# A change to a kernel

A Trainium2 kernel in raw Bass. Each change is traced through the code before it is run; then its result is given, and at the end why.

## The inputs

From the reference program:

~~~python
D_MODEL = 1024
BATCH = 1
SEQ = 512
DEPTH = 2
GRID_W = 64
CTX_LEN = 256
EPS = 1e-6
F32 = jnp.float32
N_EVEN = (DEPTH + 1) // 2
N_ODD = DEPTH // 2
SSD_HEADS = 16
SSD_HEAD_DIM = 64
SSD_INNER = SSD_HEADS * SSD_HEAD_DIM
SSD_GROUPS = 2
SSD_R = SSD_HEADS // SSD_GROUPS
SSD_STATE = 128
SSD_BC = SSD_GROUPS * SSD_STATE
SSD_CHUNK = 128
DT_MIN = 1e-3
DT_MAX = 1e-1
MLSTM_HEADS = 4
MLSTM_QK_DIM = 128
MLSTM_V_DIM = 256
MLSTM_QK = MLSTM_HEADS * MLSTM_QK_DIM
MLSTM_INNER = MLSTM_HEADS * MLSTM_V_DIM
MLSTM_CHUNK = 128
CONV_K = 3
CONV_CH = SSD_INNER + 2 * SSD_BC + 2 * MLSTM_QK
CONV_SPLITS = (SSD_INNER, SSD_BC, SSD_BC, MLSTM_QK, MLSTM_QK)
EVEN_SPLITS = (CONV_CH, SSD_INNER, MLSTM_INNER, MLSTM_INNER, 2 * SSD_HEADS, 2 * MLSTM_HEADS, 2 * MLSTM_HEADS)
EVEN_PROJ = sum(EVEN_SPLITS)
EVEN_MIX = SSD_INNER + MLSTM_INNER
ATT_HEAD_DIM = 64
SWA_HEADS = 8
SWA_KV_HEADS = 2
DENSE_HEADS = 8
DENSE_KV_HEADS = 2
WINDOW = 128
BLOCK = 128
ROPE_THETA = 10000.0
N_GROUPS = 4
~~~

The reference program's inputs, by name, type and shape:

~~~text
x: float32 [1, 512, 1024]
c: float32 [1, 1024]
ctx: float32 [1, 256, 1024]
c_ctx: float32 [1024]
ada_w: float32 [2, 1024, 6144]
ada_b: float32 [2, 6144]
norm1_w: float32 [2, 1024]
norm2_w: float32 [2, 1024]
ev_w_in: float32 [1, 1024, 5680]
ev_conv_w: float32 [1, 3, 2560]
ev_conv_b: float32 [1, 2560]
ev_dt_bias: float32 [1, 2, 16]
ev_a_log: float32 [1, 2, 16]
ev_d_skip: float32 [1, 16]
ev_ssd_norm_w: float32 [1, 1024]
ev_ig_bias: float32 [1, 2, 4]
ev_fg_bias: float32 [1, 2, 4]
ev_mlstm_norm_w: float32 [1, 1024]
ev_w_out: float32 [1, 2048, 1024]
od_w_in: float32 [1, 1024, 1536]
od_sink: float32 [1, 8]
od_q_norm_w: float32 [1, 64]
od_k_norm_w: float32 [1, 64]
od_w_out: float32 [1, 1024, 1024]
moe_w_group: float32 [2, 1024, 4]
moe_w_expert: float32 [2, 1024, 16]
moe_w_gate: float32 [2, 4, 4, 1024, 256]
moe_w_up: float32 [2, 4, 4, 1024, 256]
moe_w_down: float32 [2, 4, 4, 256, 1024]
final_norm_w: float32 [1024]
~~~

## The kernel

This version passes the check below. Parts that the changes do not touch are left out, as marked.

~~~python
from contextlib import ExitStack
import numpy as np
import concourse.bass as bass
from concourse import mybir
from concourse.alu_op_type import AluOpType as ALU
F32 = mybir.dt.float32
BF16 = mybir.dt.bfloat16
I32 = mybir.dt.int32
ACT = mybir.ActivationFunctionType
AX = mybir.AxisListType
P = 128
D = 1024
KD = D // P
# ... lines 14 to 19 left out
BANK = 512
SSD_HEADS, SSD_P, SSD_GROUPS, SSD_STATE = 16, 64, 2, 128
ML_HEADS, ML_QK, ML_V = 4, 128, 256
# ... lines 23 to 47 left out
def load_router(kit, sp, layer):
    for cols, name in ((slice(0, 4), "moe_w_group"), (slice(4, 20), "moe_w_expert")):
        sp.dma_start(kit.wr[:, :, cols], kit.A[name][layer].rearrange("(k p) n -> p k n", p=P)).then_inc(kit.wr_loaded, 16)
class Kit:
# ... lines 52 to 54 left out
        self.consts = self.keep("consts", [P, NCONST])
# ... lines 56 to 64 left out
    def retire(self, prefix, kept=()):
        done = [s for n, s in zip(self.names, self.sems) if n.startswith(prefix) and s not in kept]
        left = [(n, s) for n, s in zip(self.names, self.sems) if s not in done]
        self.names, self.sems = [n for n, _s in left], [s for _n, s in left]
        self.nc.clear_and_free_semaphores(done)
    def dram(self, name, shape, dt=F32):
        return self.nc.dram_tensor(name, shape, dt).ap()
    def keep(self, name, shape, dt=F32):
        return self.stack.enter_context(self.nc.sbuf_tensor(name, shape, dt))
def phase_front(kit):
    nc, A, consts, aT = kit.nc, kit.A, kit.consts, kit.aT
    with ExitStack() as st:
        sb = lambda n, s, d=F32: st.enter_context(nc.sbuf_tensor(f"fr_{n}", s, d))
        ps = lambda n, s: st.enter_context(nc.psum_tensor(f"fr_{n}", s, F32))
# ... lines 79 to 87 left out
        S = lambda n: kit.sem("fr_" + n)
# ... lines 89 to 116 left out
        def _(act):
# ... lines 118 to 137 left out
            def normalise(T):
# ... lines 139 to 141 left out
                nc.scalar.activation(xn[:, T, :], x[:, T, :], ACT.Copy, scale=rs[:, T:T + 1]).then_inc(xn_act, 1)
            def take(T):
                act.wait_ge(x_turned, T + 1)
                nc.scalar.copy(aT[:, 0:KD // 2, T * P:(T + 1) * P], ps_x[T % 2][:, 0:KD // 2, :]).then_inc(act_out, 1)
# ... lines 146 to 155 left out
        def _(dve):
# ... lines 157 to 160 left out
            def square(T):
# ... lines 162 to 166 left out
                V.tensor_reduce(ss[:, T:T + 1], junk2[:, :], AX.X, ALU.add).then_inc(ss_dve, 1)
# ... lines 168 to 226 left out
        last = nc.tensor.matmul(out[32 * j:32 * j + 32, :], ccol[:, k, :], w[:, j * BANK:(j + 1) * BANK],
                                start=(k == 0), stop=(k == KD - 1))
# ... lines 229 to 260 left out
    kit.w_tail = scope.enter_context(kit.nc.sbuf_tensor("ie_w_tail", [P, KD, TAILW], F32))
    kit.mixed = scope.enter_context(kit.nc.sbuf_tensor("ie_mixed", [P, 3 * KH * TH], F32))
    high = kit.room[:, GATE_COLS * TOK:]
    kit.w_conv = [high[:, h * KD * 2 * P:(h + 1) * KD * 2 * P].rearrange("p (k n) -> p k n", k=KD) for h in range(2)]
    kit.ada_acc1 = high[:, 2 * KD * 2 * P:2 * KD * 2 * P + ADA_W]
    kit.tail_clear, kit.tail_loaded = kit.sem("ie_tail_clear"), kit.sem("ie_tail_loaded")
    kit.w_loaded = [kit.sem(f"ie_w_loaded{h}") for h in range(2)]
# ... lines 268 to 275 left out
    kit.clear_first, kit.load_first = clear_first, load_first
def phase_in_even(kit):
    nc, A, consts, aT, pcol = kit.nc, kit.A, kit.consts, kit.aT, kit.pcol
# ... lines 279 to 294 left out
    with ExitStack() as st:
        sb = lambda n, s, d=F32: st.enter_context(nc.sbuf_tensor(f"ie_{n}", s, d))
# ... lines 297 to 334 left out
        S = lambda n: kit.sem("ie_" + n)
# ... lines 336 to 353 left out
        kit.z_stored = z_stored = [S(f"z_stored{s}") for s in range(4)]
        kit.z_all = 16 * ZBLOCKS
# ... lines 356 to 487 left out
        def _(sp):
            small = [(sc["bias"][:, :], A["ev_dt_bias"].rearrange("a d h -> (a d h)")), (sc["alog"][:, :], A["ev_a_log"].rearrange("a d h -> (a d h)")),
# ... lines 490 to 495 left out
            for q in range(2, PAIRS):
# ... lines 497 to 499 left out
                for s in range(4):
                    sp.dma_start(y_rows[:, at[i - 1]:at[i], 4 * h + s, :], zeros.unsqueeze(1).to_broadcast([P, at[i] - at[i - 1], BANK // 4])).then_inc(y_cleared, 16)
# ... lines 502 to 736 left out
        def _(act):
            def soft(n0, n1, asked):
# ... lines 739 to 741 left out
                for dst, src, func, scale in steps[n0:n1]:
                    nc.scalar.activation(dst[:, :], src[:, :], func, scale=scale).then_inc(act_gave, 1)
            for k in BY_ACT:
                for cond, a, b in ((1, 0, CTX), (0, CTX, TOK)):
                    scale, bias = scale_of(cond, k)
                    last = nc.scalar.activation(aT[:, k, a:b], aT[:, k, a:b], ACT.Identity, scale=scale, bias=bias)
                last.then_inc(aT_act, 1)
            def x1(q):
# ... lines 750 to 762 left out
                nc.scalar.copy(dst, region(q, 0)).then_inc(x1_taken, 1)
# ... lines 764 to 822 left out
        def _(dve):
# ... lines 824 to 826 left out
            for k in range(KD):
                if k not in BY_ACT:
                    for cond, a, b in ((1, 0, CTX), (0, CTX, TOK)):
                        scale, bias = scale_of(cond, k)
# ... lines 831 to 992 left out
    after = kit.room5[:, 2 * (NT + 1) * D:RING * SLOT]
    kit.room, kit.beside = after[:, 0:20 * TOK], after[:, 20 * TOK:20 * TOK + 2 * BANK]
# ... lines 995 to 1003 left out
    kit.rc_tiles = {n: [] for n, _shape in shapes}
# ... lines 1005 to 1007 left out
    kit.rc_loaded = {n: [kit.sem(f"rc_{n}_loaded{d}") for d in range(2)] for n in kit.rc_tiles}
# ... lines 1009 to 1018 left out
def phase_recurrent(kit):
    nc, consts = kit.nc, kit.consts
    HD, MV = SSD_HEADS * SSD_P, ML_HEADS * ML_V
# ... lines 1022 to 1030 left out
    with ExitStack() as st:
        sb = lambda n, s: st.enter_context(nc.sbuf_tensor(f"rc_{n}", s, F32))
        two = lambda n, s: [sb(f"{n}{d}", s) for d in range(2)]
        ps = lambda n, s: st.enter_context(nc.psum_tensor(f"rc_{n}", s, F32))
# ... lines 1035 to 1042 left out
        ps_a, ps_n, ps_s = ps("ps_a", [P, HD]), ps("ps_n", [P, ML_HEADS, BANK]), ps("ps_s", [P, 2 * BANK])
        across = lambda a, n: ps_s[:, a:a + n * P].rearrange("p (g l) -> p g l", l=P)
        qk, cb, cbm = across(0, ML_HEADS), across(BANK, SSD_GROUPS), across(BANK + SSD_GROUPS * P, SSD_GROUPS)
        S = lambda n: kit.sem("rc_" + n)
# ... lines 1047 to 1055 left out
        y_last, kit.wr_loaded = S("y_last"), S("wr_loaded")
        first_skip, first_gated, first_squared, first_mean, first_root = (
            S(n) for n in ("first_skip", "first_gated", "first_squared", "first_mean", "first_root"))
        kit.first_loaded = first_loaded = S("first_loaded")
# ... lines 1060 to 1113 left out
        def _(pool):
# ... lines 1115 to 1158 left out
            def add_skip():
                heads = kit.xs[:, :].rearrange("p (h x) -> p h x", x=SSD_P)
                pool.wait_ge(first_loaded, 64)
                G.tensor_tensor(heads, heads, kit.dsk[:, :].unsqueeze(2).to_broadcast([P, SSD_HEADS, SSD_P]), ALU.mult).then_inc(first_skip, 1)
# ... lines 1163 to 1184 left out
        def _(act):
            ACTV = nc.scalar.activation
            ACTV(neg[:, :, :], kit.tokM[:, :, 0:NML], ACT.Copy, scale=-1.0).then_inc(neg_ready, 1)
            def decays_m(n):
# ... lines 1189 to 1196 left out
                ACTV(pt[d][:, :, :], pt[d][:, :, :], ACT.Exp, scale=-1.0).then_inc(pexp_ready, 1)
# ... lines 1198 to 1203 left out
            def decays_s(n):
                d = n % 2
                act.wait_ge(relu_done, 2 * n + 2)
                ACTV(mt[d][:, :, :], mt[d][:, :, :], ACT.Exp, scale=-1.0).then_inc(exp_ready, 1)
# ... lines 1208 to 1308 left out
        def _(dve):
# ... lines 1310 to 1312 left out
            def mask_scores(n):
# ... lines 1314 to 1316 left out
                TT(cbm, cb, mask.unsqueeze(1).to_broadcast([P, SSD_GROUPS, P]), ALU.mult).then_inc(cbm_ready, 1)
                STT(qk, qk, float(ML_QK) ** -0.5, mask.unsqueeze(1).to_broadcast([P, ML_HEADS, P]), ALU.mult, ALU.mult).then_inc(cbm_ready, 1)
# ... lines 1319 to 1330 left out
            def take_yoff(n):
# ... lines 1332 to 1335 left out
                TT(heads(y_place(n)), heads(ps_a[:, :]), kit.tokS[:, T, 64 + 16 * d:80 + 16 * d].unsqueeze(2).to_broadcast([P, SSD_HEADS, SSD_P]),
                   ALU.mult).then_inc(yoff_taken, 1)
            def invert(n):
                d, T = STEPS[n]
                dve.wait_ge(num_ready, n + 1)
                TT(den[d][:, :], ps_n[:, :, ML_V], kit.tokM[:, T, 96 + 4 * d:100 + 4 * d], ALU.max).then_inc(den_ready, 1)
# ... lines 1342 to 1410 left out
def phase_out(kit, layer, sources, w_out, K, h_out):
    nc, A, consts = kit.nc, kit.A, kit.consts
    even = layer == 0
# ... lines 1414 to 1418 left out
    count = len(tiles)
    PIECE = 2
    begin_weights(kit, layer)
    with ExitStack() as st:
        sb = lambda n, s, d=F32: st.enter_context(nc.sbuf_tensor(f"po{layer}_{n}", s, d))
        ps = lambda n, s: st.enter_context(nc.psum_tensor(f"po{layer}_{n}", s, F32))
        w = kit.room5[:, 2 * (NT + 1) * D:RING * SLOT].rearrange("p (k d) -> p k d", d=D) if even else None
# ... lines 1426 to 1428 left out
        yT = [sb(f"yT{j}", [P, K, P]) for j in range(2)] if even else None
        n1 = sb("n1", [P, D])
        tT = kit.yacc[:, NT, :].rearrange("p (k q) -> p k q", q=P) if even else sb("tT", [P, KD, P])
        junk = sb("junk", [P, D])
        junk2 = kit.hacc[:, NT, :] if even else junk
        ss, rs = sb("ss", [P, 8]), sb("rs", [P, 8])
        s2, r2 = sb("s2", [P, 2]), sb("r2", [P, count])
        wr, wr_loaded = kit.wr, kit.wr_loaded
# ... lines 1437 to 1451 stand in the diff
        in_loaded, in_free, h_loaded = S("in_loaded"), S("in_free"), [S(f"h_loaded{j}") for j in range(2)]
        skip_ready, yg_ready, squared, ss_ready, rs_half, rs_ready, mix_ready = (
            S(n) for n in ("skip_ready", "yg_ready", "squared", "ss_ready", "rs_half", "rs_ready", "mix_ready"))
        turned, yT_act, yT_dve, y_ready, gated, h_ready, sq_ready, r2_half, r2_ready, tm_ready, t_ready = (
            S(n) for n in ("turned", "yT_act", "yT_dve", "y_ready", "gated", "h_ready", "sq_ready", "r2_half", "r2_ready", "tm_ready", "t_ready"))
# ... lines 1457 to 1462 stand in the diff
        block = st.enter_context(nc.Block(no_gpsimd_drain=True))
        def rows_here(eng, n):
# ... lines 1465 to 1471 left out
        def _(sp):
            if even:
                w_view = w_out.rearrange("(k p) n -> p k n", p=P)
            def load_in(n):
                T = tiles[n][3]
                rows_T = slice(T * P, (T + 1) * P)
                if even:
# ... lines 1479 to 1489 left out
            def early_rows(n):
                sp.wait_ge(t_stored[n % 2], n // 2 * 16 + 16)
                load_early(kit, sp, layer, n)
            if even:
# ... lines 1494 to 1496 left out
            for n in range(1, count):
                if n + 1 < count:
                    load_in(n + 1)
                load_h(n)
                if not even:
                    for piece in range(3 * (n - 1), 3 * n):
                        load_early(kit, sp, layer, piece)
                elif n >= 2:
                    early_rows(n - 2)
            if even:
                early_rows(count - 2)
        @block.gpsimd
        def _(pool):
# ... lines 1510 to 1517 left out
            def load_table():
                if even:
# ... lines 1520 to 1523 left out
            def prepare(n):
                rows_here(pool, n)
                G.tensor_tensor(xs[:, :].rearrange("p (h x) -> p h x", x=SSD_P), xs[:, :].rearrange("p (h x) -> p h x", x=SSD_P),
                                dsk[:, :].unsqueeze(2).to_broadcast([P, SSD_HEADS, SSD_P]), ALU.mult).then_inc(skip_ready, 1)
                pool.wait_ge(skip_ready, n * 2 - 1)
                G.tensor_tensor(yrow(n), yrow(n), xs[:, :], ALU.add).then_inc(skip_ready, 1)
            def store(n):
# ... lines 1531 to 1534 left out
                if n >= 2:
                    pool.wait_ge(t_stored[n % 2], n // 2 * 16)
                pool.dma_start(kit.t[rows_T, :], yrow(n)).then_inc(t_stored[n % 2], 16)
            if even:
                prepare(1)
            load_table()
            for done in (("ie_", "rc_") if even else ("io_", "at_")):
                kit.retire(done, (kit.wr_loaded, kit.first_loaded))
            for n in range(count):
                if even and n + 2 < count:
                    prepare(n + 2)
                store(n)
            if even:
                pool.wait_ge(tab_loaded, 32)
            for j in range(2):
                pool.wait_ge(h_stored[j], 16 * (count // 2))
        @block.scalar
        def _(act):
# ... lines 1553 to 1571 left out
            def take_turned(n):
                act.wait_ge(turned, n + 1)
                nc.scalar.copy(yT[n % 2][:, 0:K // 2, :], ps_t[:, 0:K // 2, :]).then_inc(yT_act, 1)
# ... lines 1575 to 1582 stand in the diff
                    act.wait_ge(sq_ready, n)
                ACTV(junk2[:, :], h[n % 2][:, :], ACT.Square, accum_out=s2[:, 0:1]).then_inc(sq_ready, 1)
            def root(n):
                act.wait_ge(r2_half, n + 1)
                nc.scalar.sqrt(r2[:, n:n + 1], s2[:, 1:2]).then_inc(r2_ready, 1)
            if even:
                take_turned(0)
                for k in range(K // 2):
                    if k % PIECE == 0:
                        act.wait_ge(w_loaded[k // PIECE], 16)
                    ACTV(w[:, k, :], w[:, k, :], ACT.Copy, scale=kit.pcol[:, COL_SSD + k:COL_SSD + k + 1]).then_inc(w_act, 1)
                prepare(1)
# ... lines 1595 to 1610 stand in the diff
            TT, TS, STT = V.tensor_tensor, V.tensor_scalar, V.scalar_tensor_tensor
            ch = Chain(dve, chain_v)
            def prepare(n):
# ... lines 1614 to 1617 left out
                scale(n, ss)
            def scale(n, sums):
# ... lines 1620 to 1632 left out
            def take_turned(n):
                dve.wait_ge(turned, n + 1)
                V.tensor_copy(yT[n % 2][:, K // 2:K, :], ps_t[:, K // 2:K, :]).then_inc(yT_dve, 1)
# ... lines 1636 to 1648 left out
            def norm(n):
                s = tiles[n][2]
                if n == 0 or tiles[n - 1][2] != s:
                    dve.wait_ge(mod_loaded[s], 48 if s == 0 else 32)
                    STT(sc2[s][:, :], sc2[s][:, :], 1.0, w2[:, :], ALU.add, ALU.mult).then_inc(s2_ready[s], 1)
                dve.wait_ge(sq_ready, n + 1)
                ch(TS(s2[:, 0:1], s2[:, 0:1], 1.0 / D, EPS, ALU.mult, ALU.add))
                V.reciprocal(s2[:, 1:2], s2[:, 0:1]).then_inc(r2_half, 1)
                dve.wait_ge(r2_ready, n + 1)
                dve.wait_ge(s2_ready[s], 1)
                STT(n1[:, :], h[n % 2][:, :], r2[:, n:n + 1], sc2[s][:, :], ALU.mult, ALU.mult).then_inc(tm_ready, 1)
                dve.wait_ge(tm_ready, n + 1)
                TT(yrow(n).rearrange("p (k q) -> p k q", q=P), n1[:, :].rearrange("p (q k) -> p k q", q=P),
                   sh2[s][:, :].rearrange("p (q k) -> p k q", q=P), ALU.add).then_inc(t_ready, 1)
            def fold_router():
                dve.wait_ge(cols_turned, 1)
# ... lines 1665 to 1676 stand in the diff
                ch(V.tensor_copy(shift[:, :, :].rearrange("p s n -> p (s n)"), ps_r[:, BANK - 20 * len(sources):BANK]))
                dve.sem_inc(cols_out, 1)
            def take_logits(n):
                s = tiles[n][2]
                dve.wait_ge(logits_done, n + 1)
                dve.wait_ge(r2_ready, n + 1)
                STT(kit.logits[:, n, :], ps_r[:, 0:20], r2[:, n:n + 1], shift[:, s, :], ALU.mult, ALU.add).then_inc(logits_out, 1)
            if even:
# ... lines 1685 to 1692 left out
            for n in range(count):
                if even and n + 1 < count:
                    take_turned(n + 1)
# ... lines 1696 to 1716 stand in the diff
        def _(pe):
            def turn(n):
                pe.wait_ge(mix_ready, n + 1)
                if n >= 3:
                    pe.wait_ge(tT_ready, n - 2)
                for k in range(K):
                    rows = yrow(n) if k < KD else hrow(n)
                    last = nc.tensor.transpose(ps_t[:, k, :], rows[:, k % KD * P:(k % KD + 1) * P], consts[:, 0:P])
                last.then_inc(turned, 1)
            def product(n, c):
                if even and c == 0:
# ... lines 1728 to 1731 left out
                for k in range(K):
                    if n == 0 and c == 0:
                        pe.wait_ge(kit.ow_loaded[k], 32)
                    last = nc.tensor.matmul(ps_y[:, c * BANK:(c + 1) * BANK], yT[n % 2][:, k, :] if even else kit.oT[:, k, n * P:(n + 1) * P], (w[:, k] if even else kit.ow[k])[:, c * BANK:(c + 1) * BANK],
# ... lines 1736 to 1750 left out
            def turn_t(n):
                pe.wait_ge(h_ready, 2 * n + 2)
                if even and n + 1 < count:
                    pe.wait_ge(yT_act, min(n + 3, count))
                    pe.wait_ge(yT_dve, min(n + 3, count))
                elif n and n + 1 < count:
                    pe.wait_ge(tT_ready, n)
                for k in range(KD):
                    last = nc.tensor.transpose(ps_t[:, KD + k, :], h[n % 2][:, k * P:(k + 1) * P], consts[:, 0:P])
                last.then_inc(t_turned, 1)
            def turn_columns():
                pe.wait_ge(cols_loaded, 16 * NV)
                nc.tensor.transpose(ps_r[:, 32:32 + NV * KD], vec[:, :], consts[0:NV * KD, 0:NV * KD]).then_inc(cols_turned, 1)
            def sum_shift():
                pe.wait_ge(part_ready, 1)
                nc.tensor.matmul(ps_r[:, BANK - 20 * len(sources):BANK], consts[:, C_ONE:C_ONE + P], part[:, :, :].rearrange("p s n -> p (s n)"),
                                 start=True, stop=True).then_inc(part_summed, 1)
            def logits(n):
                pe.wait_ge(tT_ready, n + 1)
                s = tiles[n][2]
                pe.wait_ge(wrs_ready, s + 1)
# ... lines 1772 to 1786 stand in the diff
                        sum_shift()
                    product(n, 1)
# ... lines 1789 to 1792 left out
                elif n and n + 1 < count:
                    product(n, 0)
                    if n == 2:
                        sum_shift()
# ... lines 1797 to 1806 stand in the diff
                    turn(1)
                else:
# ... lines 1809 to 1818 stand in the diff
LANES = P // LANE
RING = 5
MAXGEN = 16
class Places:
    def __init__(self, tiles, fixed, strips, order, ring):
        self.fixed, self.strips, self.order = fixed, strips, order
        self.items = [q for q in order for _ in range(strips[q])]
        assert len(strips) == NEXP and len(self.items) % LANES == 0 and sorted(order) == [q for q in range(NEXP) if strips[q]]
        self.passes = len(self.items) // LANES
        self.first = {q: self.items.index(q) // LANES for q in order}
        self.last = {q: (len(self.items) - 1 - self.items[::-1].index(q)) // LANES for q in order}
        self.base = [LANE * self.items.index(q) if strips[q] else 0 for q in range(NEXP)]
# ... lines 1831 to 1835 left out
        self.before = {q: turns[i - RING] if i >= RING else None for i, q in enumerate(turns)}
# ... lines 1837 to 1841 left out
        rows, price, most = tiles * P * 2, sorted(LANE * n + 1 for n in strips), 0
# ... lines 1843 to 1846 left out
        rest, others = tiles * P * 2 - LANE * sum(strips[:fixed]), NEXP - fixed
        assert rest > others * LANE * strips[fixed] and set(self.items[0:LANES]) == {0}
# ... lines 1849 to 1859 left out
def host_route():
# ... lines 1861 to 1867 left out
    for layer, places in enumerate(PLACES):
# ... lines 1869 to 1871 left out
        r[:, at + 2 * NEXP:at + 3 * NEXP] = [LANE * n for n in places.strips]
    return r
def route_stage(kit, layer, tile0, N, st, ps_one, ps_two):
    nc, consts = kit.nc, kit.consts
    NQ, NE = 2 * N, NCK + 1
    places = PLACES[layer]
    sb = lambda n, s, d=F32: st.enter_context(nc.sbuf_tensor(f"rt{layer}_{n}", s, d))
# ... lines 1879 to 1881 left out
    prod = sb("prod", [P, N, 4, 4])
    full = [sb(f"full{a}", [P, N, NEXP]) for a in range(2)]
    slots = sb("slots", [P, N, NEXP])
    both = sb("both", [P, N, NEXP], BF16)
# ... lines 1886 to 1894 left out
    kit.late_hot = late_hot
# ... lines 1896 to 1902 left out
    S = lambda n: kit.sem(f"rt{layer}_" + n)
    exp_asked, exp_given, chosen, counted, spread, placed, given, listed = (
        S(n) for n in ("exp_asked", "exp_given", "chosen", "counted", "spread", "placed", "given", "listed"))
# ... lines 1906 to 1908 left out
        S(n) for n in ("ids0_ready", "hot0_ready", "first_listed", "first_ready", "planned", "weighed"))
    kit.planned, kit.weighed = planned, weighed
    def sync(sp):
        for tiles_stored in kit.t_stored:
            sp.wait_ge(tiles_stored, 16 * (N // 2))
        for piece in range(EARLY[layer], 3 * places.fixed):
            load_early(kit, sp, layer, piece)
# ... lines 1916 to 1929 left out
    def gpsimd(pool):
# ... lines 1931 to 1933 left out
        for tiles_stored in kit.t_stored:
# ... lines 1935 to 1938 left out
        G.tensor_tensor(ids[:, :, 1, :], past[:, :, :], tab[:, R_TILE + 2 * tile0:R_TILE + 2 * tile0 + NQ].unsqueeze(2).to_broadcast([P, NQ, NE]), ALU.mult).then_inc(given, 1)
# ... lines 1940 to 1946 left out
    def scalar_late(act):
        act.wait_ge(spread, 1)
        nc.scalar.activation(ids[:, :, 0, :], past[:, :, :], ACT.Copy, scale=tab[:, R_PART:R_PART + 1]).then_inc(given_act, 1)
# ... lines 1950 to 1972 left out
    def vector(dve):
        V = nc.vector
        TT, TS, STT, RED = V.tensor_tensor, V.tensor_scalar, V.scalar_tensor_tensor, V.tensor_reduce
# ... lines 1976 to 2007 left out
        TT(hot0[:, :, :], tab[:, R_ROW:R_ROW + P].unsqueeze(1).to_broadcast([P, N, P]), key0[:, :].unsqueeze(2).to_broadcast([P, N, P]), ALU.is_equal).then_inc(hot0_ready, 1)
# ... lines 2009 to 2045 left out
        TT(row_hot[:, :, :], tab[:, R_ROW:R_ROW + P].unsqueeze(1).to_broadcast([P, NQ, P]), row[:, :].unsqueeze(2).to_broadcast([P, NQ, P]), ALU.is_equal).then_inc(placed, 1)
        ch(TT(cmp[:, :, :], tab[:, R_NUM:R_NUM + MAXGEN].unsqueeze(2).to_broadcast([P, MAXGEN, NEXP]),
              end[:, :].unsqueeze(1).to_broadcast([P, MAXGEN, NEXP]), ALU.is_ge))
        ch(RED(cexp[:, :], cmp[:, :, :], AX.X, ALU.add))
# ... lines 2050 to 2068 left out
    def weigh(dve):
        V = nc.vector
        TT, TS, RED = V.tensor_tensor, V.tensor_scalar, V.tensor_reduce
        ch = kit.route_chain
        dve.wait_ge(exp_given, 2)
        ch(RED(pg[:, :, 0], ex[:, :, :], AX.X, ALU.add))
# ... lines 2075 to 2079 left out
        ch(TT(hot, tab[:, R_ROW:R_ROW + P].unsqueeze(1).to_broadcast([P, 2 * LATE, P]),
              within[:, :, :].rearrange("p t a -> p (t a)").unsqueeze(2).to_broadcast([P, 2 * LATE, P]), ALU.is_equal))
        ch(TT(hot, hot, kit.wts[:, 0:LATE, :].rearrange("p t a -> p (t a)").unsqueeze(2).to_broadcast([P, 2 * LATE, P]), ALU.mult))
# ... lines 2083 to 2087 left out
def begin_weights(kit, layer):
    A = kit.A
    GU = 2 * KD * FF
    kit.wgu = [kit.slot[s][:, 0:GU].rearrange("p (c k f) -> p c k f", c=2, k=KD) for s in range(RING)]
    kit.wd = [kit.slot[s][:, GU:GU + FF // P * D].rearrange("p (k d) -> p k d", d=D) for s in range(RING)]
    kit.wgu_loaded, kit.wd_loaded = ([kit.sem(f"ex{layer}_{n}{j}") for j in range(RING)] for n in ("wgu_loaded", "wd_loaded"))
    kit.w_views = [A[n][layer].rearrange("g e (p k) f -> (g e) p k f", p=P) for n in ("moe_w_gate", "moe_w_up", "moe_w_down")]
# ... lines 2095 to 2101 left out
    kit.load_c, kit.load_gu, kit.load_d = load_c, load_gu, load_d
def load_early(kit, sp, layer, piece):
    q, c = piece // 3, piece % 3
# ... lines 2105 to 2110 left out
    kit.xg = [scope.enter_context(nc.sbuf_tensor(f"ex{layer}_xg{j}", [P, D], F32)) for j in range(2)]
    kit.x_loaded = [kit.sem(f"ex{layer}_x_loaded{j}") for j in range(2)]
# ... lines 2113 to 2115 left out
    kit.gather_pass = gather_pass
def phase_experts(kit, layer, tile0, N):
    nc, A, consts = kit.nc, kit.A, kit.consts
# ... lines 2119 to 2125 left out
    with ExitStack() as st:
        sb = lambda n, s, d=F32: st.enter_context(nc.sbuf_tensor(f"ex{layer}_{n}", s, d))
        ps = lambda n, s: st.enter_context(nc.psum_tensor(f"ex{layer}_{n}", s, F32))
# ... lines 2129 to 2134 left out
        ps_gu = [ps(f"ps_gu{j}", [P, 2, FF]) for j in range(2)]
        ps_h, ps_x, ps_d = ps("ps_h", [P, 2, FF]), ps("ps_x", [P, KD, P]), ps("ps_d", [P, D])
        S = lambda n: kit.sem(f"ex{layer}_" + n)
        passed, whole_free = S("passed"), S("whole_free")
        late_turned, late_taken = S("late_turned"), S("late_taken")
        kit.late_summed = late_summed = S("late_summed")
# ... lines 2141 to 2148 left out
        kit.late_sum = late_sum
# ... lines 2150 to 2180 left out
        def _(pool):
# ... lines 2182 to 2191 left out
                                        in_offset=bass.IndirectOffsetOnAxis(ap=idx[:, 0:1], axis=0)).then_inc(x_loaded[WB], 16)
            pool.wait_ge(kit.planned, 2)
            pool.wait_ge(y_stored[LB], held[LB] * 16)
# ... lines 2195 to 2200 stand in the diff
                    kit.gather_final(pool, t)
        @block.tensor
        def _(pe):
# ... lines 2204 to 2310 left out
        def _(act):
            def take_x(c, s, whole=False):
                act.wait_ge(x_turned, c + 1)
                half = KD if whole else KD // 2
                nc.scalar.copy(xT[s][:, 0:half, :], ps_x[:, 0:half, :]).then_inc(xT_act, 1)
# ... lines 2316 to 2318 left out
            def give(c, s, stored, at=None):
                act.wait_ge(d_ready, c + 1)
                if layer == 0:
                    if stored is not None:
                        act.wait_ge(y_stored[s], stored)
                    nc.scalar.copy(y[s][:, 0:BANK], ps_d[:, 0:BANK]).then_inc(y_act, 1)
# ... lines 2325 to 2344 left out
            nc.scalar.copy(late_w[:, :, :].rearrange("p t q -> p (t q)"), ps_late[:, 0:LATE * P]).then_inc(late_taken, 1)
            if layer == 0:
                act.wait_ge(kit.cy_loaded[0], 32)
                act.wait_ge(kit.weighed, 2)
                nc.scalar.activation(kit.cya[0][:, :], kit.cya[0][:, :], ACT.Copy, scale=kit.wts[:, 0, 0:1]).then_inc(late_taken, 1)
# ... lines 2350 to 2416 left out
    sb = lambda n, s: scope.enter_context(nc.sbuf_tensor(f"fn_{n}", s, F32))
    kit.fx, kit.fgate, kit.fw = sb("x", [P, NT - CT, D]), sb("gate", [P, D]), sb("w", [P, D])
    over = kit.room5[:, 2 * SLOT:4 * SLOT].rearrange("p (a t d) -> p a t d", a=3, d=D)
    kit.fya, kit.fyb, kit.fxn = over[:, 0, :, :], over[:, 1, :, :], over[:, 2, :, :]
    kit.fx_loaded, kit.frow_loaded = kit.sem("fn_x_loaded"), kit.sem("fn_row_loaded")
    kit.fya_loaded, kit.fyb_loaded = ([kit.sem(f"fn_{n}{t}") for t in range(NT - CT)] for n in ("ya_loaded", "yb_loaded"))
# ... lines 2423 to 2431 left out
    kit.load_final_row, kit.load_final, kit.gather_final = load_first, load_rows, gather_rows
def last_stage(kit, st):
    nc = kit.nc
    N = NT - CT
    x, fw = kit.fx, kit.fw
    sb = lambda n, s: st.enter_context(nc.sbuf_tensor(f"fn_{n}", s, F32))
    ya, yb, xn = kit.fya, kit.fyb, kit.fxn
    junk, ss, rs = sb("junk", [P, D]), sb("ss", [P, N]), sb("rs", [P, N])
    S = lambda n: kit.sem("fn_" + n)
    ya_loaded, yb_loaded = kit.fya_loaded, kit.fyb_loaded
    summed, h_ready, squared, mean_ready, rs_ready, xn_ready, stored, warm = (
        S(n) for n in ("summed", "h_ready", "squared", "mean_ready", "rs_ready", "xn_ready", "stored", "warm"))
    kit.late_added = h_ready
# ... lines 2445 to 2467 left out
    def vector(dve):
        V = nc.vector
        TT, TS, STT = V.tensor_tensor, V.tensor_scalar, V.scalar_tensor_tensor
# ... lines 2471 to 2474 left out
        def norm(t):
            dve.wait_ge(squared, t + 1)
            TS(ss[:, t:t + 1], ss[:, t:t + 1], 1.0 / D, EPS, ALU.mult, ALU.add).then_inc(mean_ready, 1)
            dve.wait_ge(mean_ready, 2 * t + 1)
            V.reciprocal(ss[:, t:t + 1], ss[:, t:t + 1]).then_inc(mean_ready, 1)
            dve.wait_ge(rs_ready, t + 1)
            STT(xn[:, t, :], x[:, t, :], rs[:, t:t + 1], fw[:, :], ALU.mult, ALU.mult).then_inc(xn_ready, 1)
# ... lines 2482 to 2493 left out
    kit.final = {"scalar": scalar, "add": add, "vector": vector, "sync": sync}
HD, HEADS, KVH = 64, 8, 2
# ... lines 2496 to 2509 left out
    sb = lambda n, s: scope.enter_context(nc.sbuf_tensor(f"io_{n}", s, F32))
    kit.od_w = kit.room5[:, 2 * SLOT:4 * SLOT].rearrange("p (k n) -> p k n", n=QKV)
    kit.odd_slots = (2, 3)
    kit.wn_row, kit.rope = sb("wn_row", [P, 2, HD]), sb("rope", [P, NT - CT, NROPE])
    kit.cya, kit.cyb = [sb("ya0", [P, D])], [sb("yb0", [P, D])]
    kit.cx, kit.cgate = [sb(f"x{j}", [P, D]) for j in range(3)], [sb(f"gate{s}", [P, D]) for s in range(2)]
    S = lambda n: kit.sem("io_" + n)
    kit.od_loaded, kit.small_loaded, kit.gate_loaded = [S(f"od_loaded{c}") for c in range(3)], S("small_loaded"), S("gate_loaded")
# ... lines 2518 to 2541 left out
def phase_in_odd(kit):
# ... lines 2543 to 2545 left out
    with ExitStack() as st:
        sb = lambda n, s, d=F32: st.enter_context(nc.sbuf_tensor(f"io_{n}", s, d))
        ps = lambda n, s: st.enter_context(nc.psum_tensor(f"io_{n}", s, F32))
# ... lines 2549 to 2590 left out
        def _(pool):
# ... lines 2592 to 2600 left out
            for j, heads in enumerate((slice(0, HEADS), slice(HEADS, NR))):
                nc.gpsimd.tensor_copy(wn[:, heads, :], wn_row[:, j, :].unsqueeze(1).to_broadcast([P, heads.stop - heads.start, HD])).then_inc(wn_ready, 1)
# ... lines 2603 to 2673 left out
        def _(act):
            ACTV = nc.scalar.activation
            def scale_first(n):
                j = n % RING
                act.wait_ge(y_loaded[j], n // RING * 32 + 32)
                ACTV(ya[j][:, :], ya[j][:, :], ACT.Copy, scale=kit.wts[:, n, 0:1]).then_inc(first_scaled, 1)
            def norm(n):
                j = n % RING
                if n == 0:
                    act.sem_inc(first_scaled, 1)
                elif n != 1:
                    scale_first(n)
                act.wait_ge(h_ready, n + 1)
                if n:
                    act.wait_ge(sq_ready, n)
                ACTV(junk[:, :], x[j][:, :], ACT.Square, accum_out=css[:, j, 0:1]).then_inc(sq_ready, 1)
                act.wait_ge(rc_half, n + 1)
                nc.scalar.sqrt(crs[:, j:j + 1], css[:, j, 1:2]).then_inc(rc_ready, 1)
                act.wait_ge(rc_ready, n + 1)
                ACTV(xn[j][:, :], x[j][:, :], ACT.Copy, scale=crs[:, j:j + 1]).then_inc(xn_ready, 1)
# ... lines 2694 to 2704 left out
            for T in range(NT):
# ... lines 2706 to 2710 left out
                nc.scalar.copy(proj[:, T, :].rearrange("p (a n) -> p a n", a=2)[:, :, 512:768], ps_kv(T)[:, :].rearrange("p (a n) -> p a n", a=2)).then_inc(taken[KV], 1)
                if T >= CT:
                    act.wait_ge(done[QS], T - CT + 1)
                    nc.scalar.copy(proj[:, T, 0:512], ps_w[QS][:, :]).then_inc(taken[QS], 1)
                if CT <= T < NT - 1:
                    take_x(T + 1)
                if T >= CT:
                    act.wait_ge(done[QD], T - CT + 1)
                    nc.scalar.copy(proj[:, T, HALF_W:HALF_W + 512], ps_w[QD][:, :]).then_inc(taken[QD], 1)
# ... lines 2720 to 2722 left out
                if T > CT:
                    act.wait_ge(q_turned, T - CT)
                    nc.scalar.copy(qT[:, T - 1 - CT, :, :], ps_q[:, :, :]).then_inc(q_taken, 1)
            act.wait_ge(q_turned, NT - CT)
            nc.scalar.copy(qT[:, NT - 1 - CT, :, :], ps_q[:, :, :]).then_inc(q_taken, 1)
        @block.vector
        def _(dve):
# ... lines 2730 to 2733 left out
            def norm(n):
                j, s = n % RING, 0 if n < CT else 1
                if n == 0:
                    dve.sem_inc(summed, 2)
                    dve.sem_inc(h_ready, 1)
                else:
                    dve.wait_ge(y_loaded[j], n // RING * 32 + 32)
                    dve.wait_ge(first_scaled, n + 1)
                    STT(ya[j][:, :], yb[j][:, :], kit.wts[:, n, 1:2], ya[j][:, :], ALU.mult, ALU.add).then_inc(summed, 1)
                    dve.wait_ge(summed, n * 2 + 1)
                    TT(ya[j][:, :], ya[j][:, :], gate[s][:, :], ALU.mult).then_inc(summed, 1)
                    dve.wait_ge(summed, n * 2 + 2)
                    dve.wait_ge(x_loaded[j], n // RING * 16 + 16)
                    TT(x[j][:, :], x[j][:, :], ya[j][:, :], ALU.add).then_inc(h_ready, 1)
                dve.wait_ge(sq_ready, n + 1)
                ch(TS(css[:, j, 0:1], css[:, j, 0:1], 1.0 / D, EPS, ALU.mult, ALU.add))
                V.reciprocal(css[:, j, 1:2], css[:, j, 0:1]).then_inc(rc_half, 1)
# ... lines 2751 to 2812 left out
def phase_attention(kit):
# ... lines 2814 to 2825 left out
    with ExitStack() as st:
        sb = lambda n, s, d=F32: st.enter_context(nc.sbuf_tensor(f"at_{n}", s, d))
        ps = lambda n, s: st.enter_context(nc.psum_tensor(f"at_{n}", s, F32))
# ... lines 2829 to 2835 left out
        ps_s = [ps(f"ps_s{u}", [P, 2 * BANK]) for u in range(2)]
        ps_t = [ps(f"ps_t{b}", [P, BANK]) for b in range(3)]
# ... lines 2838 to 2869 left out
        def _(pool):
# ... lines 2871 to 2879 left out
            G.tensor_copy(sel[:, :, :, :], consts[0:8, 0:8].rearrange("k (u j) -> k j u", j=4).unsqueeze(3).to_broadcast([8, 4, 2, HD])).then_inc(sel_ready, 1)
# ... lines 2881 to 2963 left out
        def _(act):
# ... lines 2965 to 2979 left out
            def copy(g):
                i, kind, j = GROUPS[g]
                tiles = halves(i, kind)[0]
                for u in range(2):
                    what = ("t", g, u, 0)
                    act.wait_ge(t_ready, place[what] + 1)
                    nc.scalar.copy(pT[g // 4 % 2][u][:, 0:len(tiles), j, :], ps_t[place[what] % 3][:, 0:len(tiles) * P].rearrange("p (t q) -> p t q", q=P)).then_inc(t_act, 1)
            def take_spread(b):
# ... lines 2988 to 2991 left out
                nc.scalar.copy(rec_b[:, :], ps_t[place[what] % 3][:, :]).then_inc(t_act, 1)
# ... lines 2993 to 3002 left out
        def _(dve):
# ... lines 3004 to 3028 left out
            def copy(g, u):
                i, kind, j = GROUPS[g]
                tiles = halves(i, kind)[1]
                what = ("t", g, u, 1)
                dve.wait_ge(t_ready, place[what] + 1)
                V.tensor_copy(pT[g // 4 % 2][u][:, tiles[0]:tiles[-1] + 1, j, :], ps_t[place[what] % 3][:, 0:len(tiles) * P].rearrange("p (t q) -> p t q", q=P)).then_inc(t_dve, 1)
# ... lines 3035 to 3040 left out
            def take_rec(b):
                what = ("rec", b)
                dve.wait_ge(t_ready, place[what] + 1)
                V.tensor_copy(rec_t[:, :], ps_t[place[what] % 3][0:8, 0:P]).then_inc(t_dve, 1)
# ... lines 3045 to 3069 left out
def program(nc, A, out):
    with ExitStack() as stack:
# ... lines 3072 to 3085 left out
        def hold(scope, name, shape):
            return scope.enter_context(nc.sbuf_tensor(name, shape, F32))
# ... lines 3088 to 3132 left out
def kernel(**inputs):
# ... lines 3134 to 3140 left out
    for name in _INS + list(tables):
        a = tables[name] if name in tables else _np.ascontiguousarray(inputs[name])
        arrays[f"in_{name}_dram"] = a
        A[name] = nc.dram_tensor(f"in_{name}_dram", a.shape, _mybir.dt.from_np(a.dtype), kind="ExternalInput").ap()
# ... lines 3145 to 3148 left out
~~~

## The check

Each version is built for the chip and then run in the instruction-level simulator with its race detector on. The run must end, and the outputs must be finite and agree with the reference within bounds. A version can fail by a data race, a semaphore race, a deadlock, NaN or inf, wrong values, a read of memory that it has not written, or a refusal by the build. The simulator fills memory that was never written with NaN and refuses most reads of bytes that still belong to an earlier tile.

## Change 1, to the kernel above

~~~diff
--- before.py
+++ after.py
@@ -1437,15 +1437,19 @@
         NV = 1 + 2 * len(sources)
         NSRC = len(sources)
         vec = kit.tokS[0:NV * KD, 0, :] if even else sb("vec", [NV * KD, P])
-        small = kit.tokM[:, :, :].rearrange("p t c -> p (t c)") if even else sb("small", [P, 5 * P])
+        small = kit.tokM[:, :, :].rearrange("p t c -> p (t c)") if even else sb("small", [P, 6 * P])
         piece = lambda a, *shape: small[:, a:a + int(np.prod(shape))].rearrange("p (a b) -> p a b", b=shape[1])
         vcol, part, shift = piece(0, NV, KD), piece(40, NSRC, 20), piece(80, NSRC, 20)
-        prod, wrs = piece(120, KD, 20), [piece(280 + 160 * s, KD, 20) for s in range(NSRC)]
+        wrs = [piece(120 + 32 * KD * s, KD, 32) for s in range(NSRC)]
+        prod = kit.tokS[:, 1:3, :].rearrange("p t c -> p (t c)")[:, 0:KD * 20].rearrange("p (k n) -> p k n", n=20) if even else piece(376, KD, 20)
+        strips = kit.tokS[:, 3, :] if even else small[:, 536:536 + P]
+        fold = kit.tokS[:, 4, 0:20] if even else small[:, 664:684]
         if even:
             xs, zo, dsk = kit.xs, kit.zo, kit.dsk
         ps_t = ps("ps_t", [P, 2 * KD, P])
         ps_y = ps("ps_y", [P, D])
         ps_r = ps("ps_r", [P, BANK])
+        ps_s = ps("ps_s", [P, BANK])
         S = lambda n: kit.sem(f"po{layer}_" + n)
         w_loaded, w_act, w_dve = [S(f"w_loaded{q}") for q in range(K // PIECE)], S("w_act"), S("w_dve")
         gate_loaded, mod_loaded, s2_ready = ([S(f"{n}{s}") for s in range(len(sources))] for n in ("gate_loaded", "mod_loaded", "s2_ready"))
@@ -1457,6 +1461,7 @@
         h_stored, t_stored = ([S(f"{n}{j}") for j in range(2)] for n in ("h_stored", "t_stored"))
         kit.t_stored = t_stored
         t_turned, tT_ready, logits_done, logits_out = S("t_turned"), S("tT_ready"), S("logits_done"), S("logits_out")
+        strips_done, strips_out = S("strips_done"), S("strips_out")
         chain_v = S("chain_v")
         cols_loaded, cols_turned, cols_out, part_ready, part_summed, wrs_ready, tab_loaded = (
             S(n) for n in ("cols_loaded", "cols_turned", "cols_out", "part_ready", "part_summed", "wrs_ready", "tab_loaded"))
@@ -1575,8 +1580,13 @@
             def take_t(n):
                 act.wait_ge(t_turned, n + 1)
                 if n:
+                    act.wait_ge(strips_done, n)
+                nc.scalar.copy(tT[:, :, :], ps_t[:, KD:2 * KD, :]).then_inc(tT_ready, 1)
+            def take_strips(n):
+                act.wait_ge(strips_done, n + 1)
+                if n:
                     act.wait_ge(logits_done, n)
-                nc.scalar.copy(tT[:, :, :], ps_t[:, KD:2 * KD, :]).then_inc(tT_ready, 1)
+                nc.scalar.copy(strips, ps_s[:, 0:P]).then_inc(strips_out, 1)
             def square(n):
                 act.wait_ge(h_ready, 2 * n + 2)
                 if n:
@@ -1595,16 +1605,22 @@
             for n in range(count):
                 if even and n >= 2:
                     take_t(n - 2)
+                if even and n > 2:
+                    take_strips(n - 2)
                 if even and n + 1 < count:
                     take_turned(n + 1)
                 if even and n + 2 < count:
                     prepare(n + 2)
+                if even and n == 2:
+                    take_strips(0)
                 if n and (not even or n + 1 == count):
                     take_t(n - 1)
+                    take_strips(n - 1)
                 square(n)
                 if n + 1 == count:
                     take_t(n)
                 root(n)
+            take_strips(count - 1)
         @block.vector
         def _(dve):
             V = nc.vector
@@ -1665,12 +1681,14 @@
                 ch(V.tensor_copy(vcol[:, :, :].rearrange("p v k -> p (v k)"), ps_r[:, 32:32 + NV * KD]))
                 dve.sem_inc(cols_out, 1)
                 dve.wait_ge(wr_loaded, 32)
+                V.tensor_reduce(fold, consts[:, 0:P].rearrange("p (j n) -> p n j", n=32)[:, 0:20, :], AX.X, ALU.add)
                 for s in range(len(sources)):
                     scale, add = vcol[:, 1 + 2 * s, :], vcol[:, 2 + 2 * s, :]
                     ch(STT(scale, scale, 1.0, vcol[:, 0, :], ALU.add, ALU.mult))
                     ch(TT(prod[:, :, :], wr[:, :, :], add.unsqueeze(2).to_broadcast([P, KD, 20]), ALU.mult))
                     ch(V.tensor_reduce(part[:, s, :], prod[:, :, :].rearrange("p k n -> p n k"), AX.X, ALU.add))
-                    TT(wrs[s][:, :, :], wr[:, :, :], scale.unsqueeze(2).to_broadcast([P, KD, 20]), ALU.mult).then_inc(wrs_ready, 1)
+                    V.memset(wrs[s][:, :, 20:32], 0.0)
+                    TT(wrs[s][:, :, 0:20], wr[:, :, :], scale.unsqueeze(2).to_broadcast([P, KD, 20]), ALU.mult).then_inc(wrs_ready, 1)
                 dve.sem_inc(part_ready, 1)
             def take_shift():
                 dve.wait_ge(part_summed, 1)
@@ -1696,21 +1714,21 @@
                 gates(n, 0)
                 if n == (2 if even else 1):
                     take_shift()
-                if even and n >= 3:
+                if not even and n >= 2:
                     take_logits(n - 2)
                 if even and n + 2 < count:
                     prepare(n + 2)
                 if even and n == 1:
                     fold_router()
                 gates(n, 1)
+                if even and n >= 3:
+                    take_logits(n - 2)
+                if not even and n == 0:
+                    fold_router()
+                norm(n)
                 if even and n == 2:
                     take_logits(0)
                 if n + 1 == count:
-                    take_logits(n - 1)
-                if not even and n == 0:
-                    fold_router()
-                norm(n)
-                if not even and 0 < n < count - 1:
                     take_logits(n - 1)
             take_logits(count - 1)
         @block.tensor
@@ -1772,15 +1790,23 @@
                 if n == 0:
                     pe.wait_ge(cols_out, 2)
                 else:
+                    pe.wait_ge(strips_out, n)
+                for k in range(KD):
+                    j = k % 4
+                    last = nc.tensor.matmul(ps_s[32 * j:32 * j + 32, 0:P], wrs[s][:, k, :], tT[:, k, :], start=(k < 4), stop=(k >= 4))
+                last.then_inc(strips_done, 1)
+            def fold_logits(n):
+                pe.wait_ge(strips_out, n + 1)
+                if n:
                     pe.wait_ge(logits_out, n)
-                for k in range(KD):
-                    last = nc.tensor.matmul(ps_r[:, 0:20], tT[:, k, :], wrs[s][:, k, :], start=(k == 0), stop=(k == KD - 1))
-                last.then_inc(logits_done, 1)
+                nc.tensor.matmul(ps_r[:, 0:20], strips, fold, start=True, stop=True).then_inc(logits_done, 1)
             if even:
                 turn(0)
             for n in range(count):
                 if not even:
                     product(n, 0)
+                    if n >= 2:
+                        fold_logits(n - 2)
                     if n:
                         turn_t(n - 1)
                     if n == 1:
@@ -1797,10 +1823,14 @@
                     elif n > 2:
                         logits(n - 2)
                     turn(n + 1)
+                    if n > 2:
+                        fold_logits(n - 2)
                     product(n, 1)
                     if n == 2:
                         logits(0)
                     turn_t(n - 1)
+                    if n == 2:
+                        fold_logits(0)
                 elif n == 0:
                     first_product()
                     turn_columns()
@@ -1809,10 +1839,13 @@
                     product(n, 0)
                     logits(n - 2)
                     turn_t(n - 1)
+                    fold_logits(n - 2)
                     product(n, 1)
                     logits(n - 1)
+            fold_logits(count - 2)
             turn_t(count - 1)
             logits(count - 1)
+            fold_logits(count - 1)
 NGRP, EPG, FF = 4, 4, 256
 NEXP = NGRP * EPG
 LANE = 32
@@ -2195,6 +2228,7 @@
             wait_alone(pool, y_stored[WB], n * 16 + held[WB] * 16, passed)
             if layer == 0:
                 kit.gather_odd(pool, 0)
+                kit.retire("po0_", kit.t_stored)
                 pool.wait_ge(y_stored[LB], held[LB] * 16 + 16)
             else:
                 for t in range(NT - CT):
~~~

### Trace

1. The hunks in order.
- Hunk 1: `small` grows to 6*P in the odd layer; `wrs` becomes [KD, 32] per source; `prod` moves; `strips` and `fold` are new SBUF views; `ps_s` is a new PSUM bank.
- Hunk 2: semaphores `strips_done`, `strips_out`.
- Hunk 3: `take_t` waits on `strips_done`; new `take_strips` copies `ps_s[:, 0:P]` to `strips`.
- Hunk 4: ACT calls to `take_strips`.
- Hunk 5: DVE builds `fold`, zeroes `wrs[s][:, :, 20:32]`, writes `wrs[s][:, :, 0:20]`.
- Hunk 6: DVE order of `take_logits`, `fold_router`, `norm`.
- Hunks 7 to 9: `logits` writes four strips of `ps_s`; `fold_logits` writes `ps_r[:, 0:20]`; its calls.
- Hunk 10: layer-0 experts phase retires `po0_` semaphores except `kit.t_stored`.

2. PSUM space. `ps_t` is 16*128*4 = 8192 bytes, 4 banks; `ps_y` 2; `ps_r` 1; `ps_s` 1. Total 8 of 8. `route_stage` takes `ps_one`, `ps_two` as arguments, and no other PSUM tensor is printed in this phase, so the printed tensors fit exactly.

3. SBUF indices. Even: `wrs[0]` is 120..376 and `wrs[1]` 376..632; the old layout ended at 280+320 = 600. The width of `tokM` is left out; column 96+4d+4 = 104 is read per tile, and 6 tiles of 104 give 624, so at least 106 columns are needed. The slice cannot be settled. `prod` needs 160 of `tokS[:, 1:3, :]`; `vec` pairs `tokS[.., 0, :]` with width P, giving 256. `strips` is tile 3, `fold` tile 4: disjoint. Odd with one source: `wrs` 120..376, `prod` 376..536, `strips` 536..664, `fold` 664..684, below 768.

4. Accumulation. k = 0..3 start strips j = 0..3 on partitions 0, 32, 64, 96; k = 4..7 add and stop. The Trainium skill page "PSUM — Partial Sum Buffer" states that a starting matmul clears bits only on the quadrants it writes and that groups in different quadrants of one bank are independent. All 128 partitions by 128 columns are written, so `take_strips` reads nothing unwritten. `fold[p, n]` sums identity columns 32j+n, which is 1 where p%32 == n for n < 20. `strips.T @ fold` gives the token by 20 logits; pad rows are zero times zero. The values match the old sum.

5. PE and ACT counts, even layer, count = 6. ACT order: n=2 `take_t(0)`, `take_strips(0)`; n=3 `take_t(1)`, strips(1); n=4 t(2), strips(2); n=5 t(3), strips(3), t(4), strips(4), t(5); then strips(5). PE: n=2 `logits(0)`, `turn_t(1)`, `fold_logits(0)`; n=3 logits(1), fold(1); n=4 logits(2), fold(2); n=5 logits(3), fold(3), logits(4); then fold(4), `turn_t(5)`, logits(5), fold(5). Each semaphore reaches 6. `logits(n)` waits `strips_out >= n` before rewriting `ps_s`; `take_strips(n)` waits `logits_done >= n` before rewriting `strips`; `take_t(n)` waits `strips_done >= n` before rewriting `tT`. Those three reuse hazards are closed.

6. Cycle at n=2, even? ACT `take_strips(0)` needs `logits(0)`, which follows `turn(3)` and `product(2, 1)` on PE. `turn(3)` waits `mix_ready >= 4` from `prepare(3)`, issued at n=1, and `tT_ready >= 1`, issued before. `logits(0)` needs `cols_out >= 2`, from `take_shift` after `gates(2, 0)`. `turn_t(1)` waits `yT_act`, `yT_dve >= 4`, from `take_turned(3)`, which precedes `take_strips(0)` on ACT and `gates(2, 0)` on DVE. DVE `take_logits(0)` now follows `norm(2)`, whose `square(2)` follows `take_strips(0)`; `logits(0)` needs nothing from `norm(2)`. The chain resolves.

7. Cycle at n=3 and n=5? ACT `take_strips(1)` precedes `take_turned(4)` and needs `logits(1)`, which comes before `turn(4)` on PE. `fold_logits(1)` waits `logits_out >= 1`, issued at the end of DVE trip 2. `take_logits(1)` comes after `gates(3, 1)` and needs fold(1), issued before `product(3, 1)`. At n=5, fold(4) needs `take_logits(3)`, after `gates(5, 1)`; fold(5) needs `take_logits(4)`, after `norm(5)`, whose `root(5)` follows `take_t(5)` and `turn_t(5)`, both ahead of fold(5). No loop. Odd, count = 4: `fold_logits(0)` at n=2 needs strips(0), issued by ACT in trip 1; `take_logits(0)` precedes `gates(2, 1)` and needs only fold(0). The call of `logits(n - 1)` in that branch is left out.

8. Bank `ps_r`. `fold_logits(n)` waits `logits_out >= n`; fold(0) follows `logits(0)`, which waited `cols_out >= 2`, raised after `take_shift` read the bank. Ordered.

9. Is `memset(wrs[s][:, :, 20:32])` ordered before PE reads it? The memset carries no increment. The next DVE instruction writes columns 0:20, disjoint bytes, and increments `wrs_ready`; PE waits `wrs_ready >= s + 1` and reads all 32 columns. The order rests on a later instruction's completion on the same engine. The PSUM page states that VectorE's queue is strict FIFO and that an engine-attached increment fires on completion. The page "VectorE: DVE Perf Modes" warns of a following DVE read seeing stale data without a semaphore, and notes one intervening op removes it; that concerns an early start of a read, not a later completion overtaking an earlier one. The printed code uses the same shape at `last.then_inc(aT_act, 1)`, where one increment covers a run of ACT writes. The closing line is `.then_inc(wrs_ready, 1)`, which holds if DVE completes in order.

10. `fold` is likewise written without an increment. It is followed by three `ch(...)` ops and the `wrs_ready` increment; fold(0) comes after `logits(0)` waited on that semaphore. Its read of `consts` and its write to `tokS` tile 4 come in a later block than the recurrent phase's uses. `prod` is rewritten for s=1 only after the chained reduce of s=0.

11. Hunk 10. `retire("po0_", kit.t_stored)` clears the out-phase semaphores during the experts block, where nothing printed waits on a `po0_` name other than `t_stored`, which is kept. `retire` drops only the cleared names from its list, so a second call would find only the kept `t_stored`. Two more semaphores; the total cannot be formed. Whether the block boundary orders the clear against the last waits of `phase_out` depends on lines left out, as the printed retire of `ie_`, `rc_` in the next block does.

12. Weighing. No fault is certain on the printed lines: banks total 8, counts match, no cycle, values agree. The open risks, in order: the unsignalled memset read by PE, closed by `.then_inc(wrs_ready, 1)` on the next DVE instruction together with `pe.wait_ge(wrs_ready, s + 1)`; the width of `tokM` for column 632; the semaphore clear. The forecast is a pass.

Verdict before the run: it passes the check (chance of passing: 66 in 100).

### Result

The version passed the check.

## Why change 1 passed

A near version failed with a data race:

~~~text
PsumBankConflict: PSUM bank conflict (core 0): PE WRITE(po0_ps_r) and the earlier DVE READ(po0_ps_r) both use PSUM bank 6, partitions 0-31, and nothing orders them: the earlier instruction is DVE instruction #652 and engine PE is only synchronized with DVE instructions through #649.
[cut]
~~~

From that version to this one:

~~~diff
--- before.py
+++ after.py
@@ -1450,4 +1450,5 @@
         ps_y = ps("ps_y", [P, D])
         ps_r = ps("ps_r", [P, BANK])
+        ps_s = ps("ps_s", [P, BANK])
         S = lambda n: kit.sem(f"po{layer}_" + n)
         w_loaded, w_act, w_dve = [S(f"w_loaded{q}") for q in range(K // PIECE)], S("w_act"), S("w_dve")
@@ -1586,5 +1587,5 @@
                 if n:
                     act.wait_ge(logits_done, n)
-                nc.scalar.copy(strips, ps_r[:, P:2 * P]).then_inc(strips_out, 1)
+                nc.scalar.copy(strips, ps_s[:, 0:P]).then_inc(strips_out, 1)
             def square(n):
                 act.wait_ge(h_ready, 2 * n + 2)
@@ -1791,8 +1792,7 @@
                 else:
                     pe.wait_ge(strips_out, n)
-                    pe.wait_ge(logits_out, n - 1)
                 for k in range(KD):
                     j = k % 4
-                    last = nc.tensor.matmul(ps_r[32 * j:32 * j + 32, P:2 * P], wrs[s][:, k, :], tT[:, k, :], start=(k < 4), stop=(k >= 4))
+                    last = nc.tensor.matmul(ps_s[32 * j:32 * j + 32, 0:P], wrs[s][:, k, :], tT[:, k, :], start=(k < 4), stop=(k >= 4))
                 last.then_inc(strips_done, 1)
             def fold_logits(n):
~~~

The place most open to a fault is PSUM bank sharing. The Trainium skill page "PSUM — Partial Sum Buffer" gives the rule: two engines in one bank and quadrant collide even at disjoint columns. The message agrees with it.

`ps_s = ps("ps_s", [P, BANK])` keeps it right. Only PE and ACT touch `ps_s`, ordered by `act.wait_ge(strips_done, n + 1)` and `pe.wait_ge(strips_out, n)`. Only PE and DVE touch `ps_r`. The read `ps_r[:, 0:20]` in `take_logits` still stands, protected by `pe.wait_ge(logits_out, n)` in `fold_logits`.

The near version wrote the strips to `ps_r[32 * j:32 * j + 32, P:2 * P]`, in the bank that `take_logits` reads. Its `pe.wait_ge(logits_out, n - 1)` covers `take_logits(n - 2)` but not `take_logits(n - 1)`. In the even layer PE issues `fold_logits(0)` before `logits(1)`, which waits only for `logits_out >= 0`.

The message names a PE write and a DVE read of `po0_ps_r`, bank 6, partitions 0-31, with PE synchronized through #649 and the read at #652. The pair is likely strip j = 0 of `logits(n)` against `take_logits(n - 1)`; the message does not name the calls. With the strips in their own bank, that wait could be dropped. A chip run: not run.

The trace in hindsight. Steps 5 and 8 decided it: they ordered `ps_s` between PE and ACT, and `ps_r` between PE and DVE. Step 2 counted 4+2+1+1 = 8 banks. The trace never asked why the strips need their own bank, and step 12 ranked the unsignalled memset as the riskiest access instead.

Step 3 (width of `tokM`, one source in the odd layer), steps 5 to 7 (count of 6 and 4, the odd `logits` call) and step 11 rested on left-out lines. Step 9 leaned partly on passing code. The pass settles column 632, the semaphore clear and the memset order for the checker; the memset order on the chip is not run.

To carry over. When a change adds a matmul output to PSUM, list every engine that touches that bank and quadrant, whatever the columns, and check that the PE wait covers the latest read that can precede the write, not the one before it.
